# A change to a kernel

A Trainium2 kernel in Tile. Each change is traced through the code before it is run; then its result is given, and at the end why.

## The inputs

From the reference program:

~~~python
D_MODEL = 1024
BATCH = 1
SEQ = 128
DEPTH = 2
DEC_BATCH = 1
DEC_SEQ = 512
PAST_LEN = 128
GRID_W = 64
HEAD_DIM = 64
N_EVEN = (DEPTH + 1) // 2
N_ODD = DEPTH // 2
H_A = 8
Q_RANK = 256
KV_RANK = 128
NOPE_A = 64
ROPE_A = 32
V_A = 64
QK_A = NOPE_A + ROPE_A
H_B = 8
NA_ROWS = 8
NA_COLS = 16
H_C = 8
KV_C = 2
H_D = 8
KV_D = 2
SWA_HALF = 128
QBLOCK = 128
ROPE_THETA = 10000.0
EPS = 1e-6
NEG_INF = -1e30
EVEN_SPLITS = (Q_RANK, KV_RANK, ROPE_A, H_A * V_A, H_B * HEAD_DIM, H_B * HEAD_DIM, H_B * HEAD_DIM, H_B * HEAD_DIM)
EVEN_IN = sum(EVEN_SPLITS)
EVEN_MIX = H_A * V_A + H_B * HEAD_DIM
ODD_SPLITS = (H_C * HEAD_DIM, KV_C * HEAD_DIM, KV_C * HEAD_DIM, H_C * HEAD_DIM, H_D * HEAD_DIM, KV_D * HEAD_DIM, KV_D * HEAD_DIM, H_D * HEAD_DIM)
ODD_IN = sum(ODD_SPLITS)
ODD_MIX = H_C * HEAD_DIM + H_D * HEAD_DIM
kernel_name = 'hybrid_diffusion_prefix_trunk_step'
~~~

The reference program's inputs, by name, type and shape:

~~~text
x_prompt: float32 [1, 128, 1024]
x_sample: float32 [1, 512, 1024]
cache_mla_ckv: float32 [1, 1, 128, 128]
cache_mla_krope: float32 [1, 1, 128, 32]
cache_na_k: float32 [1, 1, 8, 128, 64]
cache_na_v: float32 [1, 1, 8, 128, 64]
cache_gqa_k: float32 [1, 1, 2, 128, 64]
cache_gqa_v: float32 [1, 1, 2, 128, 64]
cache_swa_k: float32 [1, 1, 2, 128, 64]
cache_swa_v: float32 [1, 1, 2, 128, 64]
c: float32 [1, 1024]
c_ctx: float32 [1024]
norm_g: float32 [2, 1024]
w_mod: float32 [2, 1024, 3072]
b_mod: float32 [2, 3072]
w_in_even: float32 [1, 1024, 2976]
mla_qa_g: float32 [1, 256]
w_q_up: float32 [1, 256, 768]
mla_kva_g: float32 [1, 128]
w_kv_up: float32 [1, 128, 1024]
mla_q_g: float32 [1, 96]
mla_k_g: float32 [1, 96]
na_q_g: float32 [1, 64]
na_k_g: float32 [1, 64]
na_rpb: float32 [1, 8, 15, 31]
w_out_even: float32 [1, 1024, 1024]
w_in_odd: float32 [1, 1024, 2560]
gqa_q_g: float32 [1, 64]
gqa_k_g: float32 [1, 64]
swa_q_g: float32 [1, 64]
swa_k_g: float32 [1, 64]
swa_sink: float32 [1, 8]
w_out_odd: float32 [1, 1024, 1024]
~~~

## The kernel

This version passes the check below. Parts that the changes do not touch are left out, as marked.

~~~python
from contextlib import ExitStack
import numpy as np
import concourse.bass as bass
import concourse.tile as tile
from concourse import mybir
from concourse._compat import with_exitstack
F32 = mybir.dt.float32
F32R = mybir.dt.float32r
AF = mybir.ActivationFunctionType
OP = mybir.AluOpType
AX = mybir.AxisListType
PSUM = bass.MemoryType.PSUM
DRAM = bass.MemoryType.DRAM
D = 1024
EPS = 1e-6
BIG = 1e30
BB = (2900, 2950, 2600, 2950)
EFILL = 3750
BUDA = 1040
CF0, CF1 = 6000, 3250
BUDC0, BUDC1 = 2000, 1900
BUDD0, BUDD = 950, 1100
NGD = 2
NW, NRAW = 9, 4
C_G, C_B, C_NAQ, C_NAK, C_MQ, C_MK, N_COLS = 0, 16, 64, 65, 66, 67, 68
R_QA, R_KVA, R_NAK, R_MQ, R_MK = 0, 256, 384, 512, 576
R_GQ, R_GK, R_SQ, R_SK, R_SINK, N_ROWS = 640, 768, 896, 1024, 1152, 1160
@with_exitstack
def trunk_kernel(ctx: ExitStack, tc: tile.TileContext, a: dict):
    nc = tc.nc
    V, S, G, T = nc.vector, nc.scalar, nc.gpsimd, nc.tensor
    dma = nc.sync.dma_start
    def pool(name, side="left", bufs=1, space=None):
        kw = dict(name=name, bufs=bufs, reuse_waits="tile")
        if space is not None:
            kw["space"] = space
        else:
            kw["side"] = side
        return tc.alloc_tile_pool(**kw)
    psum = pool("psum", space=PSUM)
    def ps_s():
        return psum.tile([128, 2, 512], F32, tag="S", name="ps_s", bufs=2)
    def ps_t():
        return psum.tile([128, 512], F32, tag="T", name="ps_t", bufs=4)
    def f32(ap):
        return ap.bitcast(F32)
    const = pool("const")
    wp = pool("wp")
    ident = const.tile([128, 128], F32, name="ident")
    cols = const.tile([128, N_COLS], F32, name="cols")
    cT = const.tile([128, 8, 2], F32, name="cT")
    sc = const.tile([128, 8, 32], F32, name="sc")
    bs1 = const.tile([128, 16], F32, name="bs1")
    modS = const.tile([128, 2, 8, 2], F32, name="modS")
    modB = const.tile([128, 2, 8, 2], F32, name="modB")
    modG = const.tile([128, 2, 8, 2], F32, name="modG")
    gcol = const.tile([128, 4], F32, name="gcol")
    S.preload_act_table_set("natural_log_exp_and_others")
    dma(out=cT, in_=a["cT"])
    dma(out=cols, in_=a["cols"])
    dma(out=ident, in_=a["ident"])
    V.memset(sc, 0.0)
    ce = const.tile([128, 8, 2], F32, name="ce")
# ... lines 64 to 74 left out
    epsc = const.tile([128, 1], F32, name="epsc")
    V.memset(epsc, EPS)
    def rstd(p, ss, n, d, nm, bias=None):
        w = p.tile([128, n], F32, tag="rw" + nm, name="rw", bufs=2)
        y = p.tile([128, n], F32, tag="ry" + nm, name="ry", bufs=2)
        t = p.tile([128, n], F32, tag="rt" + nm, name="rt", bufs=2)
        S.activation(out=y, in_=ss, func=AF.Ln, scale=1.0 / d, bias=epsc if bias is None else bias)
        if bias is None:
            V.tensor_scalar(out=w, in0=ss, scalar1=-0.5 / d, scalar2=-0.5 * EPS, op0=OP.mult, op1=OP.add)
        else:
            V.tensor_scalar(out=w, in0=ss, scalar1=1.0 / d, scalar2=bias, op0=OP.mult, op1=OP.add)
            V.tensor_scalar(out=w, in0=w, scalar1=-0.5, scalar2=None, op0=OP.mult)
        hold["act"] = S.activation(out=y, in_=y, func=AF.Exp, scale=-0.5).ins
        if n == 1:
            V.scalar_tensor_tensor(out=t, in0=y, scalar=y, in1=w, op0=OP.mult, op1=OP.mult)
        else:
            V.tensor_tensor(out=t, in0=y, in1=y, op=OP.mult)
            V.tensor_tensor(out=t, in0=t, in1=w, op=OP.mult)
        V.scalar_tensor_tensor(out=y, in0=t, scalar=1.5, in1=y, op0=OP.add, op1=OP.mult)
        return y
    def seg(src, off, n, nseg=1, stride=0):
        X = src.shape[1]
        def f(k):
            return bass.AP(tensor=src.tensor, offset=src.offset + k * 128 * X + off,
                           ap=[[X, 128], [stride, nseg], [1, n]])
        return f
    we, wo = a["w_in_even"], a["w_in_odd"]
    chunks = {}
    for p in range(4):
        chunks["BP%d" % p] = (seg(we, 928 + 128 * p, 128, 4, 512), 4, 128)
    chunks["GA"] = (seg(we, 416, 512), 1, 512)
    chunks["E0"] = (seg(we, 0, 416), 1, 416)
    chunks["C1"] = (seg(wo, 0, 256, 2, 512), 2, 256)
    chunks["GC"] = (seg(wo, 768, 512), 1, 512)
    chunks["C2"] = (seg(wo, 256, 256, 2, 1536), 2, 256)
    chunks["D1"] = (seg(wo, 1280, 512), 1, 512)
    chunks["GD"] = (seg(wo, 2048, 512), 1, 512)
    for l, w in ((0, a["w_out_even"]), (1, a["w_out_odd"])):
        for hf in range(2):
            chunks["WO%d%d" % (l, hf)] = (seg(w, 512 * hf, 512), 1, 512)
    EARLY = (range(4, 8), range(4))
    LATE = (range(4), range(4, 8))
    def wo_pieces(l):
        return [("WO%d%d" % (l, hf), k) for ks in (EARLY[l], LATE[l]) for hf in range(2) for k in ks]
    pieces = [(c, k) for c in ("BP0", "BP1", "BP2", "BP3", "E0", "GA") for k in range(8)] + wo_pieces(0)
    pieces += [(c, k) for c in ("C1", "GC", "C2", "D1", "GD") for k in range(8)] + wo_pieces(1)
    raws, W = {}, {}
    st = {"load": 0, "conv": 0}
    def load_raw():
        i = st["load"]
        if i >= len(pieces):
            return
        st["load"] += 1
        c, k = pieces[i]
        f, ns, n = chunks[c]
        if NRAW <= i < 8:
            t = yBt.rearrange("p a n -> p (a n)")[:, 512 * (i - NRAW):512 * (i - NRAW) + 512]
        else:
            t = wp.tile([128, 512], F32, tag="raw", name="raw", bufs=NRAW)
        hold["raw"] = dma(out=t[:, 0:ns * n].rearrange("p (s n) -> p s n", s=ns), in_=f(k)).ins
        raws[i] = t
    hold = {}
    def split_w(dst_hi, dst_lo, src, i):
        S.activation(out=dst_hi, in_=src, func=AF.Copy)
        (V if i % 2 else G).tensor_tensor(out=dst_lo, in0=src, in1=f32(dst_hi), op=OP.subtract)
    def after(key, f):
        with tc.issue_after(hold[key]):
            f()
    wextra = []
    def wtile():
        if wextra:
            p, nm, left = wextra[0]
            wextra[0] = (p, nm, left - 1)
            if left == 1:
                wextra.pop(0)
            return p.tile([128, 2, 512], F32R, name="%s%d" % (nm, left))
        return wp.tile([128, 2, 512], F32R, tag="W", name="W", bufs=NW)
    def conv(odd=None):
        i = st["conv"]
        if i >= len(pieces):
            return
        st["conv"] += 1
        c, k = pieces[i]
        _, ns, n = chunks[c]
        w = ns * n
        t = wtile()
        r = raws.pop(i)
        split_w(t[:, 0, 0:w], t[:, 1, 0:w], r[:, 0:w], i if odd is None else odd)
        W[c, k] = t
        if i < 4:
            after("raw", load_raw)
        elif i >= 8:
            load_raw()
    PASS = ((0, 0), (0, 1), (1, 0))
    def wmod_load(p, l, c0s, n, bufs):
        t = p.tile([128, 8, len(c0s) * n], F32, tag="wm", name="wm", bufs=bufs)
        src = a["w_mod"]
        for i, c0 in enumerate(c0s):
            hold["wm"] = dma(out=t[:, :, i * n:(i + 1) * n],
                in_=bass.AP(tensor=src.tensor, offset=src.offset + l * D * 3 * D + c0,
                            ap=[[3 * D, 128], [128 * 3 * D, 8], [1, n]])).ins
        return t
    def matvec(wm, n, out, ps):
        for r in range(2):
            for g in range(4):
                T.matmul(ps[32 * g:32 * g + 32, 0:n], lhsT=sc[:, 4 * r + g, :], rhs=wm[:, 4 * r + g, 0:n],
                         start=(r == 0), stop=(r == 1))
        S.activation(out=out, in_=ps[:, 0:n], func=AF.Copy)
    def mod_cols(p, ms, ps):
        for u in range(2):
            T.transpose(ps[:, 128 * u:128 * u + 128], ms[:, 128 * u:128 * u + 128], ident)
        mc = p.tile([128, 2, 2], F32, tag="mc", name="mc", bufs=2)
        V.tensor_reduce(out=mc, in_=ps[:, 0:256].rearrange("p (u g v) -> p u v g", u=2, g=4)[:, :, 0:2], axis=AX.X, op=OP.add)
        return mc
    def mod_T(l, j, p, ms, ps):
        mc = mod_cols(p, ms, ps)
        V.tensor_scalar(out=modS[:, l, j, :], in0=mc[:, 0], scalar1=bs1[:, 8 * l + j:8 * l + j + 1],
                        scalar2=cols[:, C_G + 8 * l + j:C_G + 8 * l + j + 1], op0=OP.add, op1=OP.mult)
        V.tensor_scalar(out=modB[:, l, j, :], in0=mc[:, 1], scalar1=cols[:, C_B + 24 * l + j:C_B + 24 * l + j + 1],
                        scalar2=None, op0=OP.add)
    def mod_G(l, i, p, ms, ps):
        mc = mod_cols(p, ms, ps)
        for u in range(2):
            j = 2 * i + u
            V.tensor_scalar(out=modG[:, l, j, :], in0=mc[:, u],
                            scalar1=cols[:, C_B + 24 * l + 16 + j:C_B + 24 * l + 17 + j], scalar2=None, op0=OP.add)
    def gate_rows(l, p, which):
        gb = p.tile([128, 1024], F32, name="gb%d" % which)
        for h in range(2):
            ps = ps_t()
            for i in range(4):
                T.transpose(ps[:, 128 * i:128 * i + 128], modG[:, l, 4 * h + i, which:which + 1].to_broadcast([128, 128]),
                            ident)
            copy_ps(gb[:, 512 * h:512 * h + 512], ps)
        return gb
    def xrow(x, t, perm):
        if t == 4:
            return a["x_prompt"]
        src = a["x_sample"]
        if perm:
            return bass.AP(tensor=src.tensor, offset=src.offset + 16 * t * D, ap=[[D, 16], [64 * D, 8], [1, D]])
        return src[128 * t:128 * t + 128, :]
    def norm_rows(p, x):
        j = p.tile([128, 1024], F32, tag="junk", name="junk", bufs=1)
        ss = p.tile([128, 1], F32, tag="nss", name="nss", bufs=2)
        S.activation(out=j, in_=x, func=AF.Square, accum_out=ss)
        r = rstd(p, ss, 1, D, "n")
        V.tensor_scalar(out=x, in0=x, scalar1=r, scalar2=None, op0=OP.mult)
    def h_evac(hT, l, j, n0, n, ps, p, v, mix=False):
        sc_, sh_ = modS[:, l, j, v:v + 1], modB[:, l, j, v:v + 1]
        hi, lo = hT[:, j, 0, n0:n0 + n], hT[:, j, 1, n0:n0 + n]
        hold["h"] = S.activation(out=hi, in_=ps, func=AF.Identity, scale=sc_, bias=sh_).ins
        t = p.tile([128, n], F32, tag="h32_%d" % n, name="h32", bufs=2)
        if mix and j % 2:
            S.activation(out=t, in_=ps, func=AF.Identity, scale=sc_, bias=sh_)
        else:
            V.tensor_scalar(out=t, in0=ps, scalar1=sc_, scalar2=sh_, op0=OP.mult, op1=OP.add)
        (V if mix and j % 2 or l == 0 and j == 7 else G).tensor_tensor(out=lo, in0=t, in1=f32(hi), op=OP.subtract)
    def tok_units(hT, t, c, c0, c1, post, last):
        box = {}
        def unit(k0):
            def f():
                if k0 == 0:
                    box["ps"] = ps_t()
                ps = box["ps"]
                for k in (k0, k0 + 1):
                    for i, (x, y) in enumerate(PASS):
                        T.matmul(ps[:, 0:c1 - c0], lhsT=hT[:, k, x, 128 * t:128 * t + 128],
                                 rhs=W[c, k][:, y, c0:c1], start=(k == 0 and i == 0), stop=(k == 7 and i == 2))
                if last:
                    conv()
                    conv()
                if k0 == 6:
                    post(t, ps)
            return f
        return [(6 * (c1 - c0) / 2.4, unit(k)) for k in (0, 2, 4, 6)]
    def gate_units(hT, c, c0, dst, p, last, bufs=2):
        box = {}
        def unit(hf, k0):
            def f():
                if hf == 0 and k0 == 0:
                    box["g"] = dst()
                if k0 == 0:
                    box["ps"] = ps_t()
                ps, g = box["ps"], box["g"]
                for k in (k0, k0 + 1):
                    for i, (x, y) in enumerate(PASS):
                        T.matmul(ps[:, 0:320], lhsT=W[c, k][:, x, c0:c0 + 128],
                                 rhs=hT[:, k, y, 320 * hf:320 * hf + 320],
                                 start=(k == 0 and i == 0), stop=(k == 7 and i == 2))
                if last and hf == 1:
                    conv()
                    conv()
                if k0 == 6:
                    gs = g[:, 320 * hf:320 * hf + 320]
                    e = p.tile([128, 320], F32, tag="ge", name="ge", bufs=bufs)
                    S.activation(out=e, in_=ps[:, 0:320], func=AF.Exp, scale=-1.0)
                    S.activation(out=e, in_=e, func=AF.Ln, bias=1.0)
                    S.activation(out=e, in_=e, func=AF.Exp, scale=-1.0)
                    V.tensor_tensor(out=gs, in0=ps[:, 0:320], in1=e, op=OP.mult)
            return f
        return [(6 * 320 / 2.4, unit(hf, k)) for hf in range(2) for k in (0, 2, 4, 6)]
    filler = []
    credit = [0.0]
    def fill(ns):
        credit[0] += ns
        while filler and credit[0] > 0:
            c, f = filler.pop(0)
            f()
            credit[0] -= c
    def drain():
        fill(1e9)
        credit[0] = 0.0
    def emit(units):
        for _, f in units:
            f()
    evn = [0]
    def copy_ps(out, in_):
        evn[0] += 1
        if evn[0] % 2:
            V.tensor_copy(out, in_)
        else:
            S.activation(out=out, in_=in_, func=AF.Copy)
    def softmax_fin(P, den, n, w):
        V.reciprocal(out=den, in_=den)
        G.tensor_tensor(out=P, in0=P, in1=den[:, :, None].to_broadcast([128, n, w]), op=OP.mult)
    def gate_mul(y, o, g, perm):
        if perm:
            V.tensor_tensor(out=y.rearrange("p (r c) -> p c r", r=8), in0=o.rearrange("p (c r) -> p c r", r=8),
                            in1=g.rearrange("p (c r) -> p c r", r=8), op=OP.mult)
        else:
            V.tensor_tensor(out=y, in0=o, in1=g, op=OP.mult)
    BANDS = ((0, 3, 0, 768), (0, 4, 3, 256), (2, 6, 8, 384), (3, 6, 12, 0))
    def band_pair(p, Q, KH, KL, Vt, nb, sink, y, g, perm, budget, mid=None, late=False, pre=None):
        Ps, PT = {}, {}
        rden = p.tile([128, 4, 128], F32, tag="rden", name="rden", bufs=1) if late else None
        for e in range(2):
            PT[e] = p.tile([128, 15, 128], F32, tag="PT", name="PT", bufs=2)
        def scores(j):
            s = ps_s()
            if j < 4:
                b0, b1 = BANDS[j][0:2]
            else:
                b0, b1 = 6, 7
            w = 128 * (b1 - b0)
            qs = slice(128 * j, 128 * j + 128)
            for e in range(2):
                T.matmul(s[:, e, 0:w], lhsT=Q[e][:, qs], rhs=KH[e][:, 128 * b0:128 * b1], start=True, stop=False)
            for e in range(2):
                T.matmul(s[:, e, 0:w], lhsT=Q[e][:, qs], rhs=KL[e][:, 128 * b0:128 * b1], start=False, stop=True)
            P = p.tile([128, 2, 512], F32, tag="P", name="P", bufs=3)
            m = p.tile([128, 2], F32, tag="m", name="m", bufs=4)
            den = p.tile([128, 2], F32, tag="den", name="den", bufs=4)
            if j < 4:
                n0 = BANDS[j][3]
                for e in range(2):
                    V.tensor_tensor_reduce(out=P[:, e, 0:w], in0=s[:, e, 0:w], in1=nb[e][:, n0:n0 + w], scale=1.0,
                                           scalar=3e38 if sink is None else sink[e][1], op0=OP.add, op1=OP.min,
                                           accum_out=m[:, e:e + 1])
                src = P
            else:
                V.tensor_reduce(out=m, in_=s[:, :, 0:w], axis=AX.X, op=OP.min)
                if sink is not None:
                    for e in range(2):
                        V.tensor_tensor(out=m[:, e:e + 1], in0=m[:, e:e + 1], in1=sink[e][1], op=OP.min)
                src = s
# ... lines 341 to 343 left out
            if sink is not None:
                es = p.tile([128, 2], F32, tag="es", name="es", bufs=4)
# ... lines 346 to 361 left out
        def transp(j):
            P, w = Ps.pop(j)
            if j == 4:
# ... lines 365 to 367 left out
                pt = p.tile([128, 256], F32, tag="PTp", name="PTp", bufs=1)
# ... lines 369 to 376 left out
        def prompt_out(pt):
            ps = ps_t()
            for e in range(2):
                T.matmul(ps[64 * e:64 * e + 64, 0:128], lhsT=Vt("p", e), rhs=pt[:, 128 * e:128 * e + 128],
                         start=True, stop=True)
            V.tensor_tensor(out=y(512, 640), in0=ps[:, 0:128], in1=g[:, 512:640], op=OP.mult)
        def norm_gate():
            ps = ps_t()
            for j in range(4):
                T.transpose(ps[:, 128 * j:128 * j + 128], rden[:, j], ident)
            V.tensor_tensor(out=g[:, 0:512], in0=ps, in1=g[:, 0:512], op=OP.mult)
        def out():
            o = ps_t()
            parts = (("c", 0, 2, 0), ("c", 11, 2, 256), (0, 1, 2, 0), (1, 2, 3, 0), (2, 6, 3, 128), (3, 10, 2, 256))
            for i, (kc, i0, nj, q0) in enumerate(parts):
                for e in range(2):
                    T.matmul(o[64 * e:64 * e + 64, q0:q0 + 128 * nj], lhsT=Vt(kc, e),
                             rhs=PT[e][:, i0:i0 + 3 * (nj - 1) + 1:3, :], start=(i == 0), stop=(i == len(parts) - 1),
                             skip_group_check=True)
            gate_mul(y(0, 512), o, g[:, 0:512], perm)
        scores(4)
# ... lines 398 to 421 left out
    class Full:
        def __init__(self, p, npair, prep, score, Vt, y, gates, g0, perm, budget, tail=None):
            self.__dict__.update(locals())
            self.P, self.PT, self.Pp = {}, {}, {}
        def gate(self, i):
            return self.gates[self.g0 + i]
        def s_step(self, h, t):
# ... lines 429 to 431 left out
            P = p.tile([128, 640], F32, tag="P", name="P", bufs=4)
            m = p.tile([128, 1], F32, tag="m", name="m", bufs=4)
            den = p.tile([128, 1], F32, tag="den", name="den", bufs=4)
# ... lines 435 to 440 left out
        def p_step(self, i):
# ... lines 442 to 445 left out
            P = p.tile([128, 2, 128], F32, tag="Pp", name="Pp", bufs=1)
            m = p.tile([128, 2], F32, tag="mp", name="mp", bufs=2)
            den = p.tile([128, 2], F32, tag="denp", name="denp", bufs=2)
# ... lines 449 to 453 left out
            self.Pp[i] = P
        def t_step(self, h, t):
            p = self.p
            if t == 0:
                self.PT[h] = p.tile([128, 5, 512], F32, tag="PT", name="PT", bufs=2)
            PT = self.PT[h]
            P = self.P[h, t]
            ps = ps_t()
            for b in range(4):
                T.transpose(ps[:, 128 * b:128 * b + 128], P[:, 128 * b:128 * b + 128], ident)
            copy_ps(PT[:, 0:4, 128 * t:128 * t + 128], ps.rearrange("p (b q) -> p b q", b=4))
            if t % 2:
                ps = ps_t()
                for u in range(2):
                    T.transpose(ps[:, 128 * u:128 * u + 128], self.P.pop((h, t - 1 + u))[:, 512:640], ident)
                copy_ps(PT[:, 4, 128 * (t - 1):128 * (t + 1)], ps[:, 0:256])
        def pt_step(self, i):
            p = self.p
            P = self.Pp.pop(i)
            ps = ps_t()
            for e in range(2):
                T.transpose(ps[:, 128 * e:128 * e + 128], P[:, e, :], ident)
            pt = p.tile([128, 256], F32, tag="PTp", name="PTp", bufs=1)
            copy_ps(pt, ps[:, 0:256])
            ps = ps_t()
            for e in range(2):
                T.matmul(ps[64 * e:64 * e + 64, 0:128], lhsT=self.Vt(4, 2 * i + e), rhs=pt[:, 128 * e:128 * e + 128],
                         start=True, stop=True)
            V.tensor_tensor(out=self.y[i][:, 512:640], in0=ps[:, 0:128], in1=self.gate(i)[:, 512:640], op=OP.mult)
        def out(self, i):
            o = ps_t()
            for kc in range(5):
                for e in range(2):
                    T.matmul(o[64 * e:64 * e + 64, :], lhsT=self.Vt(kc if kc < 4 else 5, 2 * i + e),
                             rhs=self.PT[2 * i + e][:, kc, :], start=(kc == 0), stop=(kc == 4))
            gate_mul(self.y[i][:, 0:512], o, self.gate(i)[:, 0:512], self.perm)
        def run(self):
            steps = []
            for i in range(self.npair):
                steps += [(2 * i, t) for t in range(4)] + [("p", i)] + [(2 * i + 1, t) for t in range(4)]
            LAG = 2
            self.prep(0)
            self.prep(1)
            for n in range(len(steps) + LAG):
                if n < len(steps):
                    x = steps[n]
                    if x[0] == "p":
                        self.p_step(x[1])
                    else:
                        self.s_step(*x)
                        if x[1] == 0 and 0 < x[0] < 2 * self.npair - 1:
                            self.prep(x[0] + 1)
                fill(self.budget)
                if n >= LAG:
                    x = steps[n - LAG]
                    if x[0] == "p":
                        self.pt_step(x[1])
                    else:
                        self.t_step(*x)
                        if x[0] % 2 and x[1] == 3:
                            fill(self.budget)
                            if self.tail is not None and x[0] // 2 == self.npair - 1:
                                self.tail()
                            self.out(x[0] // 2)
    def hi_lo(p, hi, lo, src, gain=None):
        if gain is None:
            S.activation(out=hi, in_=src, func=AF.Copy)
            V.tensor_tensor(out=lo, in0=src, in1=f32(hi), op=OP.subtract)
        else:
            S.activation(out=hi, in_=src, func=AF.Copy, scale=gain)
            V.scalar_tensor_tensor(out=lo, in0=src, scalar=gain, in1=f32(hi), op0=OP.mult, op1=OP.subtract)
    def acopy(out, in_, gain=None):
        if gain is None:
            S.activation(out=out, in_=in_, func=AF.Copy)
        else:
            S.activation(out=out, in_=in_, func=AF.Copy, scale=gain)
    def lo_of(out, src, hi, gain=None):
        if gain is None:
            V.tensor_tensor(out=out, in0=src, in1=f32(hi), op=OP.subtract)
        else:
            V.scalar_tensor_tensor(out=out, in0=src, scalar=gain, in1=f32(hi), op0=OP.mult, op1=OP.subtract)
    def q_stack(Q, e, ps, c0, c1, gain):
        a0, a1 = 64 * e, 64 * e + 64
        b0, b1 = 64 - 64 * e, 128 - 64 * e
        gn = None if gain is None else gain[a0:a1]
        acopy(Q[a0:a1, c0:c1], ps[a0:a1], gn)
        lo_of(Q[b0:b1, c0:c1], ps[a0:a1], Q[a0:a1, c0:c1], gn)
    def k_dup(K, e, dst, src, gain=None):
        a0, a1 = 64 * e, 64 * e + 64
        gn = None if gain is None else gain[a0:a1]
        for h0 in (0, 64):
            acopy(dst(K[h0:h0 + 64]), src[a0:a1], gn)
    def transposes(ps, srcs):
        for i, s in enumerate(srcs):
            w = s.shape[1]
            T.transpose(ps[0:w, 128 * i:128 * i + 128], s, ident)
    y0 = pool("y0", side="right")
    yBp = pool("yB", side="right")
    hp = pool("hT0", side="right")
    hT = hp.tile([128, 8, 2, 640], F32R, name="hT")
    yAt = y0.tile([128, 4, 640], F32, name="yAt")
    yBt = yBp.tile([128, 4, 640], F32, name="yBt")
    upraw = yAt.rearrange("p a n -> p (a n)")
    yA = [yAt[:, i, :] for i in range(4)]
    yB = [yBt[:, i, :] for i in range(4)]
    gA = []
    gB = []
    def new_gB():
        gB.append(bp.tile([128, 640], F32, tag="gB", name="gB", bufs=2))
        return gB[-1]
    def new_gA():
        gA.append(ga.tile([128, 640], F32, tag="gA", name="gA", bufs=4))
        return gA[-1]
    sp = pool("start")
    wms = {}
    def start_load(q):
        wms[q] = wmod_load(sp, 0, (1024 + 256 * q, 256 * q), 256, 4)
    xl = sp.tile([128, 4, 1024], F32, name="xl")
    xp = sp.tile([128, 1024], F32, name="xp")
    xs = [xl[:, t, :] for t in range(4)] + [xp]
    dma(out=xp, in_=xrow(None, 4, True))
    src = a["x_sample"]
    for r in range(8):
        dma(out=xl[r::8], in_=bass.AP(tensor=src.tensor, offset=src.offset + 64 * r * D, ap=[[D, 16], [16 * D, 4], [1, D]]))
    for q in range(4):
        if q == 1:
            start_load(q)
        if q < 2:
            load_raw()
            load_raw()
        if q != 1:
            start_load(q)
        if q >= 2:
            load_raw()
            load_raw()
    for t in (4, 0, 1, 2, 3):
        norm_rows(sp, xs[t])
    def start_mod(q):
        ps, pc = ps_t(), ps_t()
        ms = sp.tile([128, 512], F32, tag="ms", name="ms", bufs=2)
        matvec(wms.pop(q), 512, ms, ps)
        for u in range(4):
            T.transpose(pc[:, 128 * u:128 * u + 128], ms[:, 128 * u:128 * u + 128], ident)
        mc = sp.tile([128, 4, 2], F32, tag="mc", name="mc", bufs=2)
        V.tensor_reduce(out=mc, in_=pc.rearrange("p (u g v) -> p u v g", u=4, g=4)[:, :, 0:2], axis=AX.X, op=OP.add)
        for i in range(2):
            j = 2 * q + i
            V.tensor_scalar(out=modS[:, 0, j, :], in0=mc[:, i], scalar1=bs1[:, j:j + 1],
                            scalar2=cols[:, C_G + j:C_G + j + 1], op0=OP.add, op1=OP.mult)
            V.tensor_scalar(out=modB[:, 0, j, :], in0=mc[:, 2 + i], scalar1=cols[:, C_B + j:C_B + j + 1],
                            scalar2=None, op0=OP.add)
    def start_h(j):
        pa, pb = ps_t(), ps_t()
        for t in range(4):
            T.transpose(pa[:, 128 * t:128 * t + 128], xs[t][:, 128 * j:128 * j + 128], ident)
        T.transpose(pb[:, 0:128], xs[4][:, 128 * j:128 * j + 128], ident)
        h_evac(hT, 0, j, 0, 512, pa, sp, 0)
        h_evac(hT, 0, j, 512, 128, pb[:, 0:128], sp, 1)
    acc = [ps_s(), ps_s(), ps_t()]
    accs = [acc[0][:, 0], acc[0][:, 1], acc[1][:, 0], acc[1][:, 1], acc[2]]
    def start_proj(j):
        for i, (x, y) in enumerate(PASS):
            for t in range(5):
                T.matmul(accs[t][:, 0:384], lhsT=hT[:, j, x, 128 * t:128 * t + 128], rhs=W["BP0", j][:, y, 0:384],
                         start=(j == 0 and i == 0), stop=(j == 7 and i == 2), skip_group_check=True)
    def start_proj_last():
        for t in range(5):
            for i, (x, y) in enumerate(PASS):
                T.matmul(accs[t][:, 0:384], lhsT=hT[:, 7, x, 128 * t:128 * t + 128], rhs=W["BP0", 7][:, y, 0:384],
                         start=False, stop=(i == 2), skip_group_check=True)
    for j in range(8):
        if j % 2 == 0:
            start_mod(j // 2)
        start_h(j)
        after("h", conv)
        if j > 0:
            start_proj(j - 1)
    start_proj_last()
    for _ in range(NW - 8):
        conv()
    sp.release()
    e0p = pool("e0p", side="right")
    bp = pool("bp")
    naK = bp.tile([128, 4, 128], F32, name="naK")
    naV = bp.tile([128, 512], F32, name="naV")
    maskB = bp.tile([128, 896], F32, name="maskB")
    nakrow = bp.tile([128, 128], F32, name="nakrow")
    rows = a["rows"]
    KLB = [bp.tile([128, 896], F32R, name="KLB%d" % e) for e in range(2)]
    for e in range(2):
        G.memset(f32(KLB[e])[64 - 64 * e:128 - 64 * e, :], 0.0)
    def brow(t, r0, n):
        dma(out=t, in_=bass.AP(tensor=rows.tensor, offset=rows.offset + r0, ap=[[0, 128], [1, n]]))
    dma(out=naK, in_=a["nakT"])
    dma(out=naV, in_=a["nav"])
    dma(out=maskB, in_=a["maskB"])
    brow(nakrow, R_NAK, 128)
    qk, vv = {}, {}
    def b_new(p):
        qk[p] = bp.tile([128, 5, 256], F32, tag="qk", name="qk", bufs=1)
        vv[p] = bp.tile([128, 5, 128], F32, tag="vv", name="vv", bufs=2)
    def b_cache(p):
        kn = bp.tile([128, 128], F32, tag="kn", name="kn", bufs=1)
        G.tensor_tensor(out=kn, in0=qk[p][:, 4, 128:256], in1=nakrow, op=OP.mult)
        dma(out=a["new_na_k"][2 * p:2 * p + 2].rearrange("h t d -> t h d"),
            in_=kn.rearrange("t (h d) -> t h d", h=2))
        hold["nav"] = dma(out=a["new_na_v"][2 * p:2 * p + 2].rearrange("h t d -> t h d"),
                          in_=vv[p][:, 4, :].rearrange("t (h d) -> t h d", h=2)).ins
    def b_post(p):
        def f(t, ps):
            S.activation(out=vv[p][:, t, :], in_=ps[:, 256:384], func=AF.Copy)
            q = qk[p][:, t, :]
            V.tensor_copy(q, ps[:, 0:256])
            sq = bp.tile([128, 256], F32, tag="sq", name="sq", bufs=2)
            S.activation(out=sq, in_=q, func=AF.Square)
            ss = bp.tile([128, 4], F32, tag="ss", name="ss", bufs=2)
            V.tensor_reduce(out=ss, in_=sq.rearrange("p (h d) -> p h d", h=4), axis=AX.X, op=OP.add)
            r = rstd(bp, ss, 4, 64, "b")
            qv = q.rearrange("p (h d) -> p h d", h=4)
            G.tensor_tensor(out=qv, in0=qv, in1=r[:, :, None].to_broadcast([128, 4, 64]), op=OP.mult)
            if t == 4:
                b_cache(p)
        return f
    def b_prep(p):
        gq, gk = gcol[:, 0:1], gcol[:, 1:2]
        Q, KH = [], []
        for e in range(2):
            Q.append(bp.tile([128, 640], F32R, tag="Q", name="Q", bufs=2))
            KH.append(bp.tile([128, 896], F32R, tag="KH", name="KH", bufs=2))
        pq, pk = ps_t(), ps_t()
        transposes(pq, [qk[p][:, t, 0:128] for t in range(4)])
        transposes(pk, [qk[p][:, t, 128:256] for t in range(4)])
        for e in range(2):
            q_stack(Q[e], e, pq, 0, 512, gq)
        for e in range(2):
            h0, h1 = 64 * e, 64 * e + 64
            k_dup(KH[e], e, lambda z: z[:, 128:640], pk, gk)
            lo_of(KLB[e][h0:h1, 128:640], pk[h0:h1], KH[e][h0:h1, 128:640], gk[h0:h1])
        pp = ps_t()
        transposes(pp, [qk[p][:, 4, 0:128], qk[p][:, 4, 128:256]])
        for e in range(2):
            h0, h1 = 64 * e, 64 * e + 64
            q_stack(Q[e], e, pp[:, 0:128], 512, 640, gq)
            k_dup(KH[e], e, lambda z: z[:, 768:896], pp[:, 128:256], gk)
            lo_of(KLB[e][h0:h1, 768:896], pp[h0:h1, 128:256], KH[e][h0:h1, 768:896], gk[h0:h1])
            for c0 in (0, 640):
                k_dup(KH[e], e, lambda z: z[:, c0:c0 + 128], naK[:, p, :])
                lo_of(KLB[e][h0:h1, c0:c0 + 128], naK[h0:h1, p, :], KH[e][h0:h1, c0:c0 + 128])
        return Q, KH, KLB
    def b_bias(p):
        nb = []
        for e in range(2):
            r = bp.tile([128, 384], F32, tag="rpb", name="rpb", bufs=2)
            dma(out=r, in_=a["rpbT"][2 * p + e])
            t = bp.tile([128, 1152], F32, tag="nb", name="nb", bufs=2)
            G.memset(t[:, 256:384], 0.0)
            G.memset(t[:, 768:896], 0.0)
            G.tensor_tensor(out=t[:, 0:256], in0=maskB[:, 0:256], in1=r[:, 0:256], op=OP.subtract)
            G.tensor_tensor(out=t[:, 384:768], in0=maskB[:, 256:640], in1=r, op=OP.subtract)
# ... lines 713 to 715 left out
    erow = e0p.tile([128, 384], F32, name="erow")
    kr = e0p.tile([128, 6, 32], F32, name="kr")
    lats = {}
    def e0_post(t, ps):
        j = bp.tile([128, 256], F32, tag="sq", name="sq", bufs=2)
        ss = e0p.tile([128, 2], F32, tag="ess2", name="ess2", bufs=2)
# ... lines 722 to 725 left out
        l = e0p.tile([128, 384], F32, tag="lat", name="lat", bufs=5)
# ... lines 727 to 735 left out
    sq0 = bp.tile([128, 5, 256], F32, tag="PT", name="sq0", bufs=2)
    ss0 = bp.tile([128, 20], F32, name="ss0")
# ... lines 738 to 754 left out
        dma(out=kr[:, 5, :], in_=a["krope_c"])
        dma(out=upraw[:, 0:1024], in_=a["w_kv_up"])
        for k in range(2):
            dma(out=upraw[:, 1024 + 768 * k:1792 + 768 * k], in_=a["w_q_up"][128 * k:128 * k + 128, :])
    for p in range(4):
        if p == 0:
            u = gate_units(hT, "BP%d" % p, 384, new_gB, bp, True)
            with tc.issue_after(holdn):
                emit(u[:-4])
# ... lines 764 to 767 left out
        if p > 0:
            emit(gate_units(hT, "BP%d" % p, 384, new_gB, bp, True))
        if p < 3:
            b_new(p + 1)
# ... lines 772 to 776 left out
        def Vt(kc, e, p=p):
            if kc == "c":
                return naV[:, 128 * p + 64 * e:128 * p + 64 * e + 64]
            return vv[p][:, 4 if kc == "p" else kc, 64 * e:64 * e + 64]
        band_pair(bp, *prep, Vt, nb, None, lambda c0, c1, p=p: yB[p][:, c0:c1], gB[p], True, BB[p])
        drain()
    bp.release()
    ga = pool("ga")
    at = pool("at")
    Aq = at.tile([128, 5, 8, 96], F32, name="Aq")
    Ak = at.tile([128, 6, 8, 96], F32, name="Ak")
    Av = at.tile([128, 6, 8, 64], F32, name="Av")
    ep = pool("ep")
    wq = ep.tile([128, 2, 2, 768], F32R, name="wq")
    wkv = ep.tile([128, 2, 1024], F32R, name="wkv")
    ropeE = ep.tile([128, 2, 5, 32], F32, name="ropeE")
    tabs = ep.tile([128, 4, 5, 32], F32, name="tabs")
    krow = ep.tile([128, 128], F32, name="krow")
    ckT = ep.tile([128, 128], F32, name="ckT")
    ck2 = ep.tile([128, 2, 128], F32R, name="ck2")
    dma(out=ropeE, in_=a["ropeE"])
    brow(krow, R_MQ, 128)
    dma(out=ckT, in_=a["ckvT"])
# ... lines 800 to 806 left out
    krs = ep.tile([128, 6], F32, name="krs")
    def e_rope_k(t):
        j = ep.tile([128, 32], F32, tag="kj", name="kj", bufs=2)
        S.activation(out=j, in_=kr[:, t, :], func=AF.Square, accum_out=krs[:, t:t + 1])
        V.tensor_scalar(out=krs[:, t:t + 1], in0=krs[:, t:t + 1], scalar1=1.0 / 96, scalar2=EPS, op0=OP.mult, op1=OP.add)
        rot = ep.tile([128, 32], F32, tag="rot", name="rot", bufs=2)
        tt = min(t, 4)
        V.tensor_tensor(out=rot, in0=kr[:, t, :], in1=tabs[:, 2, tt, :], op=OP.mult)
        if t < 4:
            m2 = ep.tile([128, 32], F32, tag="m2", name="m2", bufs=2)
# ... lines 817 to 820 left out
    def e_kv(t, lhs):
# ... lines 822 to 830 left out
        sq = ep.tile([128, 8, 96], F32, tag="esq", name="esq", bufs=1)
        S.activation(out=sq[:, :, 0:64], in_=pv[:, :, 0:64], func=AF.Square)
        ss = ep.tile([128, 8], F32, tag="ess", name="ess", bufs=2)
# ... lines 834 to 839 left out
    def e_q(t, LT):
# ... lines 841 to 848 left out
        sq = ep.tile([128, 8, 96], F32, tag="esq", name="esq", bufs=1)
# ... lines 850 to 852 left out
        ss = ep.tile([128, 8], F32, tag="ess", name="ess", bufs=2)
# ... lines 854 to 861 left out
        m1 = ep.tile([128, 8, 32], F32, tag="qm1", name="qm1", bufs=1)
        m2 = ep.tile([128, 8, 32], F32, tag="qm2", name="qm2", bufs=1)
# ... lines 864 to 868 left out
    def e_up(t):
        l = lats.pop(t)
        ps = ps_t()
        transposes(ps, [l[:, 128 * i:128 * i + 128] for i in range(3)])
        LT = ep.tile([128, 2, 384], F32R, tag="LT", name="LT", bufs=1)
        hi_lo(ep, LT[:, 0, :], LT[:, 1, :], ps[:, 0:384])
        e_q(t, LT)
        e_kv(t, lambda x: LT[:, x, 256:384])
# ... lines 877 to 888 left out
    hp.release()
    ap = pool("ap")
    partd = pool("partd", space=DRAM)
    parts = [partd.tile([640, 1024], F32, name="part%d" % l) for l in range(2)]
    def split_y(p, yt, src, t, i):
        r = S.activation(out=yt[:, :, 0, :], in_=src[:, :, 128 * t:128 * t + 128], func=AF.Copy).ins
        (V if i % 2 else G).tensor_tensor(out=yt[:, :, 1, :], in0=src[:, :, 128 * t:128 * t + 128],
                                          in1=f32(yt[:, :, 0, :]), op=OP.subtract)
        return r
    def part_units(l, src, p):
        out = []
        for t in range(5):
            for hf in range(2):
                box = {}
                def unit(u, t=t, hf=hf, box=box):
                    def f():
                        if u == 0:
                            if hf == 0:
                                yts[t] = p.tile([128, 4, 2, 128], F32R, tag="ytp", name="ytp", bufs=2)
# ... lines 908 to 917 left out
                        if u == 1:
                            c = p.tile([128, 512], F32, tag="part", name="part", bufs=2)
# ... lines 920 to 925 left out
    def mod_units(p, l, what):
        out = []
        for i in range(4 if what == "gate" else 8):
            box = {}
            def ld(i=i, box=box):
                if what == "gate":
                    box["wm"] = wmod_load(p, l, (2048 + 256 * i,), 256, 2)
                else:
                    box["wm"] = wmod_load(p, l, (1024 + 128 * i, 128 * i), 128, 2)
            def mv(i=i, box=box):
                box["ms"] = p.tile([128, 256], F32, tag="ms", name="ms", bufs=2)
                matvec(box["wm"], 256, box["ms"], ps_t())
            def tr(i=i, box=box):
                (mod_G if what == "gate" else mod_T)(l, i, p, box["ms"], ps_t())
            out.append((ld, mv, tr))
        return out
    mods = mod_units(ap, 0, "gate") + mod_units(ap, 1, "ss") + mod_units(ap, 1, "gate")
    mods[0][0]()
    mods[1][0]()
    for i, (ld, mv, tr) in enumerate(mods):
        def f(i=i, mv=mv):
            mv()
            if i + 2 < len(mods):
                mods[i + 2][0]()
        filler += [(1000, f), (250, tr)]
    AK = {}
    gmq, gmk = gcol[:, 2:3], gcol[:, 3:4]
    def a_prep(h):
        H = ap.tile([96, 11 * 128], F32R, tag="AH", name="AH", bufs=2)
        L = ap.tile([96, 11 * 128], F32R, tag="AL", name="AL", bufs=2)
        p1, p2 = ps_t(), ps_t()
        transposes(p1, [Ak[:, t, h, :] for t in range(4)])
        hi_lo(ap, H[:, 0:512], L[:, 0:512], p1[0:96], gmk[0:96])
        transposes(p2, [Aq[:, t, h, :] for t in range(4)])
        hi_lo(ap, H[:, 768:1280], L[:, 768:1280], p2[0:96], gmq[0:96])
        p3 = ps_t()
        transposes(p3, [Ak[:, 5, h, :], Ak[:, 4, h, :], Aq[:, 4, h, :]])
        hi_lo(ap, H[:, 512:768], L[:, 512:768], p3[0:96, 0:256], gmk[0:96])
        hi_lo(ap, H[:, 1280:1408], L[:, 1280:1408], p3[0:96, 256:384], gmq[0:96])
        AK[h] = (H, L)
    def a_score(h, t, s):
        t_ = AK[h]
        if t == 4:
            for i, (x, y) in enumerate(PASS):
                T.matmul(s, lhsT=t_[x][:, 1280:1408], rhs=t_[y][:, 640:768], start=(i == 0), stop=(i == 2))
            return
        for i, (x, y) in enumerate(PASS):
            for u in range(2):
                T.matmul(s[:, u, 0:320], lhsT=t_[x][:, 768 + 128 * t:896 + 128 * t], rhs=t_[y][:, 320 * u:320 * u + 320],
                         start=(i == 0), stop=(i == 2))
    pu = part_units(0, yBt, ap)
    mix = filler[:]
    filler.clear()
    while mix or pu:
        filler.extend(mix[:1] + pu[:1] + mix[1:2])
        del mix[:2], pu[:1]
    Full(ap, 4, a_prep, a_score, lambda kc, h: Av[:, kc, h, :], yA, gA, 0, True, BUDA).run()
    drain()
    def out_proj(l, src, p, xin, start, half, done):
        ysp, xres, pres, gbs = {}, {}, {}, []
        def split(t):
            ysp[t] = p.tile([128, 4, 2, 128], F32R, tag="yt", name="yt", bufs=2 if l else 3)
            split_y(p, ysp[t], src, t, t + 1)
        def load(t):
            q = ldp if l or t % 2 == 0 else p
            x = q.tile([128, 1024], F32, tag="xres", name="xres", bufs=5 if l else 1)
            dma(out=x, in_=xin(t))
            xres[t] = x
            x = q.tile([128, 1024], F32, tag="pres", name="pres", bufs=5 if l else 1)
            dma(out=x, in_=parts[l][128 * t:128 * t + 128, :])
            pres[t] = x
            if t == 0:
                return
            G.tensor_tensor(out=x, in0=x, in1=gbs[int(t == 4)], op=OP.mult)
            hold["x"] = G.tensor_tensor(out=xres[t], in0=xres[t], in1=x, op=OP.add).ins
# ... lines 1001 to 1009 left out
        for t in range(5):
# ... lines 1011 to 1016 left out
            for hf in range(2):
# ... lines 1018 to 1023 left out
                tmp = p.tile([128, 512], F32, tag="otmp", name="otmp", bufs=1)
# ... lines 1025 to 1031 left out
            done(t, xres[t])
    ap.release()
    at.release()
    ga.release()
# ... lines 1036 to 1039 left out
    hT1 = hp.tile([128, 8, 2, 640], F32R, name="hT1")
    x1d = pool("x1d", space=DRAM)
    x1 = x1d.tile([640, 1024], F32, name="x1")
# ... lines 1043 to 1045 left out
    ropeO = cp1.tile([128, 2, 5, 64], F32, name="ropeO")
    orow = cp1.tile([128, 520], F32, name="orow")
    nsink = cp1.tile([128, 8], F32, name="nsink")
    qscale = cp1.tile([128, 1], F32, name="qscale")
    kvC = cp1.tile([128, 5, 256], F32, name="kvC")
    V.memset(qscale, -(64 ** -0.5))
    gC, gD = [], []
    def new_g(lst):
        def f():
            lst.append(cp.tile([128, 640], F32, tag="g", name="g", bufs=4))
            return lst[-1]
        return f
    otabs = {}
    def tables(i):
        t = cp1.tile([128, 2, 5, 64], F32, tag="tab%d" % (i % 2), name="tab", bufs=1)
        for u in range(2):
            r0 = 128 * i + 64 * u
            G.tensor_tensor(out=t[:, u], in0=ropeO[:, u], in1=orow[:, None, r0:r0 + 64].to_broadcast([128, 5, 64]),
                            op=OP.mult)
        otabs[i] = t
    def rope_o(m1, m2, x, n, t, tab):
        def tb(u, c0, c1):
            return tab[:, u, t, None, c0:c1].to_broadcast([128, n, c1 - c0])
        V.tensor_tensor(out=m1, in0=x, in1=tb(0, 0, 64), op=OP.mult)
        if t < 4:
            for i in range(2):
                V.tensor_tensor(out=m2[:, :, 32 * i:32 * i + 32], in0=x[:, :, 32 - 32 * i:64 - 32 * i],
                                in1=tb(1, 32 * i, 32 * i + 32), op=OP.mult)
    def norm_rope(t, ps, parts):
        n = sum(x[0] for x in parts)
        sq = cp1.tile([128, 6, 64], F32, tag="sq", name="sq", bufs=1)
        m1 = cp1.tile([128, 6, 64], F32, tag="m1", name="m1", bufs=1)
        m2 = cp1.tile([128, 6, 64], F32, tag="m2", name="m2", bufs=1)
# ... lines 1079 to 1083 left out
        ss = cp1.tile([128, 8], F32, tag="ss", name="ss", bufs=2)
# ... lines 1085 to 1093 left out
    def new_qt(p, bufs):
        return p.tile([128, 5, 256], F32, tag="qt", name="qt", bufs=bufs)
    def heads(z):
        return z.rearrange("p (h d) -> p h d", d=64)
    def kv_out(kv, kname, vname):
        for nm, c0 in ((kname, 0), (vname, 128)):
            dma(out=a[nm].rearrange("h t d -> t h d"), in_=heads(kv[:, 4, c0:c0 + 128]))
    def cpost(qdst, kv, gq, gk, names):
        def f(t, ps):
            acopy(kv[:, t, 128:256], ps[:, 384:512])
            norm_rope(t, ps, ((4, otabs[gq], heads(qdst[:, t, :])), (2, otabs[gk], heads(kv[:, t, 0:128]))))
            if t == 4:
                kv_out(kv, *names)
        return f
    def dpost(dsts):
        def f(t, ps):
            for i, d in enumerate(dsts):
                norm_rope(t, ps[:, 256 * i:256 * i + 256], ((4, otabs[2], heads(d[:, t, :])),))
        return f
    def q_prep(src, i):
        Q = [cp.tile([128, 640], F32R, tag="Q", name="Q", bufs=4) for _ in range(2)]
        pq, pp = ps_t(), ps_t()
        transposes(pq, [src[:, t, 128 * i:128 * i + 128] for t in range(4)])
        transposes(pp, [src[:, 4, 128 * i:128 * i + 128]])
        for e in range(2):
            q_stack(Q[e], e, pq, 0, 512, qscale)
            q_stack(Q[e], e, pp[:, 0:128], 512, 640, qscale)
        return Q
    def k_prep(kv, ctx_k, front):
        KH = [cp.tile([128, 896], F32R, tag="KH", name="KH", bufs=2) for _ in range(2)]
        KL = [cp.tile([128, 896], F32R, tag="KL", name="KL", bufs=2) for _ in range(2)]
# ... lines 1125 to 1138 left out
    def l1_start():
        dma(out=ropeO, in_=a["ropeO"])
        brow(orow, R_GQ, 520)
        V.tensor_scalar(out=nsink, in0=orow[:, 512:520], scalar1=-1.0, scalar2=None, op0=OP.mult)
        after("x", lambda: [tables(i) for i in range(2)])
    def l1_half(t, hf, x):
        if hf == 0:
            xns[t] = (op.tile([128, 1024], F32, tag="xn", name="xn", bufs=3),
                      op.tile([128, 2], F32, tag="nss2", name="nss2", bufs=2))
        cs = slice(512 * hf, 512 * hf + 512)
        r = S.activation(out=xns[t][0][:, cs], in_=x[:, cs], func=AF.Square, accum_out=xns[t][1][:, hf:hf + 1])
        if (t, hf) == (0, 1):
            hold["sq"] = r.ins
            after("sq", lambda: [conv(1) for _ in range(3)])
    def l1_norm(t, x):
        dma(out=x1[128 * t:128 * t + 128, :], in_=x)
        xn, ss2 = xns.pop(t)
        ss = op.tile([128, 1], F32, tag="nss", name="nss", bufs=2)
        V.tensor_tensor(out=ss, in0=ss2[:, 0:1], in1=ss2[:, 1:2], op=OP.add)
        r = rstd(op, ss, 1, D, "n")
        hold["xn"] = V.tensor_scalar(out=xn, in0=x, scalar1=r, scalar2=None, op0=OP.mult).ins
        if t == 0:
            with tc.issue_after(hold["xn"]), tc.issue_after(hold["act"]):
                for _ in range(4):
                    conv(1)
        pend.append((t, xn))
    def l1_h():
        t, xn = pend.pop(0)
        v = int(t == 4)
        for q in range(2):
            ps = ps_t()
            for i in range(4):
                j = 4 * q + i
                T.transpose(ps[:, 128 * i:128 * i + 128], xn[:, 128 * j:128 * j + 128], ident)
            for i in range(4):
                h_evac(hT1, 1, 4 * q + i, 128 * t, 128, ps[:, 128 * i:128 * i + 128], op, v, True)
    pend = []
    def l1_c1(t):
        emit(tok_units(hT1, t, "C1", 0, 512, cpost(qc[0], kvC, 0, 1, ("new_gqa_k", "new_gqa_v")), False))
    def l1_done(t, x):
        l1_norm(t, x)
        if len(pend) > 2:
            l1_h()
        if t > 2:
            l1_c1(t - 3)
    out_proj(0, yAt, op, lambda t: xrow(None, t, False), l1_start, l1_half, l1_done)
    l1_h()
    l1_c1(2)
# ... lines 1187 to 1194 left out
    ctxk = cp.tile([128, 2, 128], F32, name="ctxk")
    ctxv = cp.tile([128, 2, 128], F32, name="ctxv")
    kvD = cp.tile([128, 5, 256], F32, name="kvD")
    dma(out=ctxk[:, 0, :], in_=a["gkT"])
    dma(out=ctxk[:, 1, :], in_=a["skT"])
    dma(out=ctxv[:, 0, :], in_=a["gv"])
    dma(out=ctxv[:, 1, :], in_=a["sv"])
# ... lines 1202 to 1213 left out
    def c_score(h, t, s):
        kvh, q = h // 4, Qc[h]
        qs = slice(128 * t, 128 * t + 128)
        if t == 4:
            T.matmul(s, lhsT=q[:, qs], rhs=KHc[kvh][:, 768:896], start=True, stop=False)
            T.matmul(s, lhsT=q[:, qs], rhs=KLc[kvh][:, 768:896], start=False, stop=True)
            return
        for u in range(2):
            T.matmul(s[:, u, 0:320], lhsT=q[:, qs], rhs=KHc[kvh][:, 128 + 320 * u:448 + 320 * u], start=True, stop=False)
        for u in range(2):
            T.matmul(s[:, u, 0:320], lhsT=q[:, qs], rhs=KLc[kvh][:, 128 + 320 * u:448 + 320 * u], start=False, stop=True)
    def Vc(kc, h):
        c0 = 64 * (h // 4)
        if kc == 5:
            return ctxv[:, 0, c0:c0 + 64]
        return kvC[:, kc, 128 + c0:192 + c0]
    def c_half(i, budget, tail):
        def prep(h):
            if h % 2 == 0 and 4 * i + h not in Qc:
                Qc[4 * i + h], Qc[4 * i + h + 1] = q_prep(qc[i], h // 2)
        Full(c2, 2, prep, lambda h, t, s: c_score(4 * i + h, t, s), lambda kc, h: Vc(kc, 4 * i + h),
             [yCt[:, 2 * i + j, :] for j in range(2)], gC, 2 * i, False, budget, tail).run()
# ... lines 1236 to 1243 left out
    kd = []
    c_half(1, BUDC1, lambda: kd.extend(k_prep(kvD, ctxk[:, 1, :], True)))
    drain()
    KHd, KLd = kd
    maskD = new_qt(cp1, 2).rearrange("p t n -> p (t n)")[:, 0:1152]
    dma(out=maskD, in_=a["maskD"])
# ... lines 1250 to 1255 left out
    def d_start():
        drain()
        hp.release()
        wx2 = pool("wx2")
        y1d = pool("y1d")
        dp = pool("dp")
        wextra.append((wx2, "Wd", 3))
        yd.extend((y1d.tile([128, 4, 640], F32, name="yDt"), dp, y1d, wx2))
        for _ in range(3):
            conv()
        filler.extend(part_units(1, yCt, dp))
    for p in range(4):
        def Vt(kc, e, p=p):
            c0 = 64 * (p // 2)
            if kc == "c":
                return ctxv[:, 1, c0:c0 + 64]
            return kvD[:, 4 if kc == "p" else kc, 128 + c0:192 + c0]
        def mid(p=p):
            if p < 3:
                nxt.append(q_prep(qd[(p + 1) // 2], (p + 1) % 2))
        sink = [(orow[:, 512 + 2 * p + e:513 + 2 * p + e], nsink[:, 2 * p + e:2 * p + e + 1]) for e in range(2)]
        band_pair(dp0, nxt[p], [KHd[p // 2]] * 2, [KLd[p // 2]] * 2, Vt, [maskD, maskD], sink,
                  lambda c0, c1, p=p: yd[0][:, p, c0:c1], gD[p], False, BUDD if p else BUDD0, mid, True,
                  d_start if p == 0 else None)
    drain()
# ... lines 1281 to 1286 left out
    def l1_out(t, hf, x):
        cs = slice(512 * hf, 512 * hf + 512)
        dma(out=a["y_prompt"][:, cs] if t == 4 else a["y_sample"][128 * t:128 * t + 128, cs], in_=x[:, cs])
# ... lines 1290 to 1292 left out
_OUTS = [("y_prompt", (128, 1024)), ("y_sample", (512, 1024)), ("new_mla_ckv", (128, 128)), ("new_mla_krope", (128, 32)),
         ("new_na_k", (8, 128, 64)), ("new_na_v", (8, 128, 64)), ("new_gqa_k", (2, 128, 64)), ("new_gqa_v", (2, 128, 64)),
         ("new_swa_k", (2, 128, 64)), ("new_swa_v", (2, 128, 64))]
_SHAPES = [(1, 128, 1024), (1, 512, 1024), (1, 1, 128, 128), (1, 1, 128, 32), (1, 1, 8, 128, 64), (1, 1, 8, 128, 64),
           (1, 1, 2, 128, 64), (1, 1, 2, 128, 64), (1, 1, 2, 128, 64), (1, 1, 2, 128, 64)]
def _constants():
    out = {"ident": np.eye(128, dtype=np.float32)}
    def rope(rot, perm):
# ... lines 1301 to 1309 left out
        C = np.concatenate([c, c], -1).reshape(4, 128, rot)
        Z = np.concatenate([-s, s], -1).reshape(4, 128, rot)
# ... lines 1312 to 1314 left out
        return r
    out["ropeE"], out["ropeO"] = rope(32, True), rope(64, False)
    q = np.arange(128)
    k = np.arange(384)
# ... lines 1319 to 1330 left out
def kernel(**inputs):
# ... lines 1332 to 1337 left out
    A = _constants()
# ... lines 1339 to 1373 left out
    for name, v in A.items():
        v = ca(v)
        arrays["in_" + name] = v
        args[name] = nc.dram_tensor("in_" + name, v.shape, _mybir.dt.from_np(v.dtype), kind="ExternalInput").ap()
    for name, shape in _OUTS:
        args[name] = nc.dram_tensor("out_" + name, shape, F32, kind="ExternalOutput").ap()
    with _tile.TileContext(nc, schedule_with_timeline_sim=True) as tc:
        trunk_kernel(tc, args)
    r = _run(nc, [arrays], core_ids=[0])
    return tuple(r.results[0]["out_" + name].reshape(s) for (name, _), s in zip(_OUTS, _SHAPES))
~~~

## The check

Each version is built for the chip and then run in the instruction-level simulator with its race detector on. The run must end, and the outputs must be finite and agree with the reference within bounds. A version can fail by a data race, a semaphore race, a deadlock, NaN or inf, wrong values, a read of memory that it has not written, or a refusal by the build. The simulator fills memory that was never written with NaN and refuses most reads of bytes that still belong to an earlier tile. Tile gives a tile its slot at its first write; tiles of one tag take their slots in the order in which the code first writes them, while other ready work may be reordered; a deadlock over slots is found when the kernel is built.

## Change 1, to the kernel above

~~~diff
--- before.py
+++ after.py
@@ -215,7 +215,7 @@
             return bass.AP(tensor=src.tensor, offset=src.offset + 16 * t * D, ap=[[D, 16], [64 * D, 8], [1, D]])
         return src[128 * t:128 * t + 128, :]
     def norm_rows(p, x):
-        j = p.tile([128, 1024], F32, tag="junk", name="junk", bufs=1)
+        j = yBt.rearrange("p a n -> p (a n)")[:, 1536:2560]
         ss = p.tile([128, 1], F32, tag="nss", name="nss", bufs=2)
         S.activation(out=j, in_=x, func=AF.Square, accum_out=ss)
         r = rstd(p, ss, 1, D, "n")
@@ -573,8 +573,8 @@
     xs = [xl[:, t, :] for t in range(4)] + [xp]
     dma(out=xp, in_=xrow(None, 4, True))
     src = a["x_sample"]
-    for r in range(8):
-        dma(out=xl[r::8], in_=bass.AP(tensor=src.tensor, offset=src.offset + 64 * r * D, ap=[[D, 16], [16 * D, 4], [1, D]]))
+    for t in range(4):
+        dma(out=xl[:, t, :], in_=xrow(None, t, True))
     for q in range(4):
         if q == 1:
             start_load(q)
~~~

### Trace

1. The hunks.
 - Hunk 1, `norm_rows`: the junk output of the Square pass moves from a pool tile (tag "junk", bufs 1, 4 KiB per partition) to columns 1536:2560 of the flattened `yBt`, in pool yB on the right side.
 - Hunk 2: eight DMAs into `xl[r::8]` (16 partitions each, 4 x 1024 values) become four DMAs into `xl[:, t, :]` from `xrow(None, t, True)`.

2. Is the flat view in range? `yBt` is `[128, 4, 640]` F32, so a flat row holds 2560 elements. The slice 1536:2560 is 1024 wide and ends at the row end. `x` is `[128, 1024]` for `xs[t]` and `xp`. Shapes match, and the view steps one row in dim 0. ScalarE may write SBUF fp32, so the operand is legal.

3. Does the junk overlap the raw staging in `yBt`? `load_raw` with NRAW = 4 uses `if NRAW <= i < 8`, columns 512*(i-4) to 512*(i-4)+512.
 - i=4: 0:512.
 - i=5: 512:1024.
 - i=6: 1024:1536.
 - i=7: 1536:2048.

 The junk range 1536:2560 overlaps piece 7 in 1536:2048. Piece 7 is ("BP0", 7).

4. When is piece 7 loaded relative to `norm_rows`? The q loop issues two `load_raw` calls per q: q=0 takes i=0,1; q=1 takes i=2,3; q=2 takes i=4,5; q=3 takes i=6,7. All eight are traced before `for t in (4, 0, 1, 2, 3): norm_rows(sp, xs[t])`. So in program order the DMA of piece 7 writes `yBt` 1536:2048 first, then five Square activations overwrite it with squares of x. Afterwards `conv` with i=7 reads `raws.pop(7)`.

5. Is piece 7 reloaded or consumed before the norms? `conv` is first called in `after("h", conv)` inside the j loop, after all norms. Between step 4's load and that, nothing reads `raws[7]`. `conv` calls `load_raw` for i<4 and i>=8, which loads pieces 8 and up into the wp "raw" tag. Piece 7 is never reloaded, since `st["load"]` only rises.

6. Does the tracker order the write pair? Both writes are to the same tile, `yBt`; Tile keeps RAW/WAR/WAW dependencies through the access history, so Square waits on the piece-7 DMA and the five Squares follow each other. The later `conv` read follows the last Square. No race opens; the result is deterministic: the last Square, t=3, leaves its values there.

7. What does `conv` at i=7 read? Piece ("BP0", 7) has ns=4, n=128, w=512, so `r[:, 0:512]` is `yBt` flat 1536:2048, holding x²[:, 0:512] of row tile 3. Those are unnormalised squares, finite: Square writes `out=j` from `x` before `V.tensor_scalar(out=x, ...)` scales it. `split_w` puts them in W["BP0", 7].

8. Who uses W["BP0", 7]? `start_proj_last` multiplies hT[:, 7] by `W["BP0", 7][:, y, 0:384]` into all five accumulators, giving Q, K and V of pair 0, and the gate units of BP0 use columns 384:512. A weight chunk of 128 contraction rows is replaced by squares of order 1. These feed `new_na_k` and `new_na_v` heads 0 and 1 directly, beside y. Attention norms do not remove it, because V is not normalised. The outputs are finite and wrong.

9. Is the new DMA's source right? `xrow` with perm gives offset 16*t*D and `[[D,16],[64*D,8],[1,D]]`: 16 x 8 x 1024 elements, so partition p = 8c+r takes row 16t + c + 64r. The old form wrote partition r+8c, slot t, from 64*r*D + c*D + 16*t*D: the same row. The destination `[128, 1024]` is a 2-D view against a 3-D source `[16, 8, 1024]`; the element counts and orders match, 131072 each. Whether the builder's `dma_start` accepts unequal ranks is a question. The passing `out_proj` uses `xrow(None, t, False)`, which is plain, so it shows nothing; but `xrow`'s perm branch was written to feed a full tile, and the `[1, N]` brow-like cases have matching ranks. No printed line refuses it; it remains a residual chance of a build refusal.

10. Remaining places. `yBt` columns 2048:2560 hold nothing else at this stage; `yB[p]` is written later by `band_pair`. Removing the junk tile only frees space in `sp`. The lifetime of yB covers the start phase, since `load_raw` already writes `yBt` there.

11. Forecast. The certain fault is that the Square scratch destroys raw weight piece 7 before its conversion, on every ordered schedule; the values stay finite and differ from the reference. The rank mismatch in the new DMA is only a lesser possibility of refusal. Wrong values are expected.

Verdict before the run: it gives wrong values (chance of passing: 4 in 100).

### Result

The version produced NaN or inf.

~~~text
NonfiniteError: dt.float32@ps_t_616_set:[[512, 128], [1, 320]]_acted has 8508 nonfinite elements, 20.771484375%
~~~

## Trying a fix

Steps 3 to 8 found the overwritten piece 7. In the message, 128 x 320 is the gate slice `ps[:, 0:320]`; 8508 of those 40960 elements are 20.77%, likely overflow of `func=AF.Exp, scale=-1.0` for strongly negative gate sums from those squares.

~~~diff
--- before.py
+++ after.py
@@ -216,5 +216,5 @@
         return src[128 * t:128 * t + 128, :]
     def norm_rows(p, x):
-        j = yBt.rearrange("p a n -> p (a n)")[:, 1536:2560]
+        j = upraw[:, 0:1024]
         ss = p.tile([128, 1], F32, tag="nss", name="nss", bufs=2)
         S.activation(out=j, in_=x, func=AF.Square, accum_out=ss)
~~~

`upraw` is the flat `yAt`, with 2560 columns and no printed use before the MLA weight DMAs, so the squares destroy nothing and piece 7 reaches `conv` intact. Those later DMAs wait for the Squares. The scratch still stays out of `sp`, with no added space. The remaining risks are a left-out user of `yAt` or `norm_rows`, and an error in the new `xl` loads that the first fault hid; the row arithmetic matches. Chance of passing: 91 in 100.

The patched version passed the check.

The run confirms that moving the scratch to flat `yAt` columns 0:1024 cures the fault; the patched version was not run on a chip. Both parts of the change stay, with the scratch out of `sp` and the four `xl` loads in place, and nothing is given up. The run does not show that the nonfinite values came from Exp overflow in the BP0 gate, which remains likely. No other printed place needs mending.

## Why change 1 failed

A staged load needs its bytes untouched until its last read. Tile's ordering only fixes which write comes last; it does not keep the earlier data. Before the change a separate `junk` tile protected the staged weight. `yAt` has no staged data at this point, and its first printed load, into `upraw`, comes after the start phase.

`gate_units` then runs Exp on the negated product with no maximum subtracted, and fp32 exp overflows above about 88. That makes the BP0 gate the likely source, though the message names no instruction.

A chip would be harmed: dependencies fix the order, and the destroyed weight also gives wrong V in `new_na_v` (not run).

The trace in hindsight. Steps 3 to 7 reached the destroyed piece. Step 8 went wrong at "The outputs are finite and wrong", repeated in step 11. It named the gate units and columns 384:512, then followed only Q, K and V. The printed `S.activation(out=e, in_=ps[:, 0:320], func=AF.Exp, scale=-1.0)` has no maximum subtracted. With the step's own "squares of order 1", a sum of 128 products has a spread near 20 if h and x are of unit scale, which leaves 88 in the far tail; the reported share suggests larger products. NaN or inf therefore deserved weight beside finite wrong values in the forecast.

Step 9 left a rank mismatch open as a possible refusal. The first run reached the simulator, so the build did not refuse it, and the patched version passes with those lines still in place.

To carry over. When scratch moves into a buffer that also stages data, list each staged range live between its load and its last read. If a weight is destroyed, follow its product into every unbounded Exp before forecasting finite values.
